# A change to a kernel

A Trainium2 kernel in Tile for eight cores. Each change is traced through the code before it is run; then its result is given, and at the end why.

## The inputs

From the reference program:

~~~python
D_MODEL = 1024
BATCH = 1
SEQ = 256
DEPTH = 2
GRID_W = 64
CTX_LEN = 256
MIX_WIDTH = 2 * D_MODEL
SSD_WIDTH = D_MODEL
SSD_HEAD_DIM = 64
SSD_HEADS = SSD_WIDTH // SSD_HEAD_DIM
SSD_GROUPS = 2
SSD_HPG = SSD_HEADS // SSD_GROUPS
SSD_STATE = 128
SSD_CHUNK = 128
CONV_K = 3
CONV_CH = SSD_WIDTH + 2 * SSD_GROUPS * SSD_STATE
GLA_HEADS = 4
GLA_V_WIDTH = MIX_WIDTH - SSD_WIDTH
GLA_K_WIDTH = GLA_V_WIDTH // 2
GLA_DK = GLA_K_WIDTH // GLA_HEADS
GLA_DV = GLA_V_WIDTH // GLA_HEADS
GLA_GATE_RANK = 16
GLA_GATE_NORM = 16.0
GLA_CHUNK = 64
D_FF = 4 * D_MODEL
EPS = 1e-6
IN_COLS = (2 * SSD_WIDTH + 2 * SSD_GROUPS * SSD_STATE + 2 * SSD_HEADS
           + 2 * GLA_K_WIDTH + 2 * GLA_V_WIDTH + 2 * GLA_GATE_RANK)
kernel_name = 'hybrid_ssd_gla_prefix_dit_block'
_drawn_inputs = setup_float32
def setup_float32(seed: int = 0) -> dict:
    key = jax.random.key(0)
    ks = jax.random.split(key, 24)
    D = D_MODEL
    f32 = jnp.float32
    def nrm(k, shape, scale):
        return jax.random.normal(k, shape, f32) * scale
    dt0 = jnp.exp(jax.random.uniform(ks[10], (DEPTH, 2, SSD_HEADS), f32)
                  * (math.log(0.1) - math.log(0.001)) + math.log(0.001))
    return {
        'x': nrm(ks[0], (BATCH, SEQ, D), 1.0),
        'c': nrm(ks[1], (BATCH, D), 1.0),
        'ctx': nrm(ks[2], (BATCH, CTX_LEN, D), 1.0),
        'c_ctx': nrm(ks[3], (D,), 1.0),
        'w_ada': nrm(ks[4], (DEPTH, D, 6 * D), 0.5 * D ** -0.5),
        'b_ada': nrm(ks[5], (DEPTH, 6 * D), 0.02),
        'norm1_g': 1.0 + nrm(ks[6], (DEPTH, D), 0.02),
        'w_in': nrm(ks[7], (DEPTH, D, IN_COLS), D ** -0.5),
        'conv_w': nrm(ks[8], (DEPTH, CONV_K, CONV_K, CONV_CH), 1.0 / CONV_K),
        'conv_b': nrm(ks[9], (DEPTH, CONV_CH), 0.02),
        'dt_bias': dt0 + jnp.log(-jnp.expm1(-dt0)),
        'a_log': jnp.log(jax.random.uniform(ks[11], (DEPTH, 2, SSD_HEADS), f32, minval=1.0, maxval=16.0)),
        'd_skip': 1.0 + nrm(ks[12], (DEPTH, 2, SSD_HEADS), 0.02),
        'ssd_norm_g': 1.0 + nrm(ks[13], (DEPTH, SSD_WIDTH), 0.02),
        'gla_w2': nrm(ks[14], (DEPTH, 2, GLA_GATE_RANK, GLA_K_WIDTH), GLA_GATE_RANK ** -0.5),
        'gla_b2': nrm(ks[15], (DEPTH, 2, GLA_K_WIDTH), 0.02),
        'gla_norm_g': 1.0 + nrm(ks[16], (DEPTH, GLA_DV), 0.02),
        'w_out': nrm(ks[17], (DEPTH, MIX_WIDTH, D), MIX_WIDTH ** -0.5),
        'norm2_g': 1.0 + nrm(ks[18], (DEPTH, D), 0.02),
        'w_ff1': nrm(ks[19], (DEPTH, D, D_FF), D ** -0.5),
        'w_ff2': nrm(ks[20], (DEPTH, D_FF, D), D_FF ** -0.5),
        'final_norm_g': 1.0 + nrm(ks[21], (D,), 0.02),
    }
def setup_float32(seed=0):
    import zlib
    import numpy as np
    out = dict(_drawn_inputs(seed))
    spreads = {}
    factors = {'norm1_g': 4.978,
     'conv_b': 26.261,
     'd_skip': 200.0,
     'ssd_norm_g': 52.018,
     'gla_b2': 8.0,
     'gla_norm_g': 26.95,
     'norm2_g': 12.348,
     'final_norm_g': 20.732}
    for name, (base, spread) in spreads.items():
        noise = np.random.default_rng([zlib.crc32(name.encode()), seed]).standard_normal(out[name].shape)
        drawn = base * np.exp(spread * noise) if base else spread * noise
        out[name] = __import__('jax').numpy.asarray(drawn.astype(out[name].dtype))
    for name, factor in factors.items():
        out[name] = (out[name] * factor).astype(out[name].dtype)
    return out
def setup_inputs():
    return {k: jnp.asarray(v).astype(jnp.bfloat16) for k, v in setup_float32(0).items()}
~~~

## The kernel

This version passes the check below. Parts that the changes do not touch are left out, as marked.

~~~python
import numpy as np
import ml_dtypes
from concourse import mybir
import concourse.bass as bass
BF = mybir.dt.bfloat16
F32 = mybir.dt.float32
U8 = mybir.dt.uint8
AF = mybir.ActivationFunctionType
OP = mybir.AluOpType
AX = mybir.AxisListType
G8 = [list(range(8))]
EPS = 1e-6
CORES = ("core_a", "core_b", "hbm")
def input_shard_spec():
    return {
        "x": (None, CORES, None),
        "ctx": (None, CORES, None),
        "dt_bias": (None, None, CORES),
        "a_log": (None, None, CORES),
        "d_skip": (None, None, CORES),
        "gla_w2": (None, None, None, ("core_a", "core_b")),
        "gla_b2": (None, None, ("core_a", "core_b")),
        "w_ff1": (None, None, CORES),
        "w_ff2": (None, CORES, None),
    }
def _consts():
    rm = np.ones((128, 256), np.float32)
    rm[:, ::64] = 0.0
    p = np.arange(128)
    im = (p[:, None] % 64 == np.arange(64)[None, :]).astype(np.float32)
    sel = np.zeros((128, 2, 128), np.float32)
    sel[0, 0, :] = 1.0
    sel[64, 1, :] = 1.0
    cf = np.concatenate([rm, im, sel.reshape(128, 256)], axis=1)
    ident = np.eye(128, dtype=np.float32)
    ones = np.ones((128, 128), np.float32)
    ms = np.zeros((128, 2, 64), np.float32)
    j = p[:, None] % 64
    i = np.arange(64)[None, :]
    ms[:, 0] = i >= j
    ms[:, 1] = i <= j
    cb = np.concatenate([ident, ones, ms.reshape(128, 128)], axis=1).astype(ml_dtypes.bfloat16)
    mg = np.zeros((128, 2, 128), np.uint8)
    ii = np.arange(128)[None, :]
# ... lines 45 to 48 left out
    return cf, cb, mg.reshape(128, 256)
def bc(ap, axis, n):
    a = ap.unsqueeze(axis)
    s = list(a.shape)
    s[axis] = n
    return a.broadcast_to(s)
def kernel(tc, ins, outs):
    nc = tc.nc
    V, S_, P_, T_ = nc.vector, nc.scalar, nc.gpsimd, nc.tensor
    out = outs[0]
    NOSYNC = mybir.DependencyInfo(mybir.DependencyClass.NoSync, mybir.DependencyReason.DATA)
    def after(a, b, why):
        tc.add_manual_dep(a.ins, b.ins.name, NOSYNC, reason=why)
    last_mm = {}
    def mm(t, o, lhsT, rhs, start, stop):
        i = T_.matmul(o, lhsT, rhs, start=start, stop=stop, skip_group_check=True)
        if id(t) in last_mm:
            after(i, last_mm[id(t)][0], "bank order")
        last_mm[id(t)] = (i, t)
        return i
    cf, cb, mg = _consts()
    d_cf = nc.inline_tensor(cf, name="own_cf")
    d_cb = nc.inline_tensor(cb, name="own_cb")
    d_mg = nc.inline_tensor(mg, name="own_mg")
    with tc.sbuf_pool(name="per", bufs=1) as per, tc.sbuf_pool(name="wk", bufs=2) as wk, \
            tc.psum_pool(name="ps", bufs=8) as pp:
        def PT(shape, dt, name):
            return per.tile(shape, dt, name=name, tag=name)
        OWN = ("raw", "xbc", "actC", "zr", "ug", "pay", "rec", "Hb", "Sb")
        def WT(shape, dt, name):
            nb = int(np.prod(shape[1:])) * (4 if dt == F32 else 2)
            if name.startswith(OWN):
                return wk.tile(shape, dt, name=name, tag=name, bufs=1)
            if nb <= 512:
                return wk.tile(shape, dt, name=name, tag=name, bufs=2)
            tag, b = ("k1", 13) if nb <= 1024 else ("k2", 7) if nb <= 2048 else ("k4", 3)
            return wk.tile(shape, dt, name=name, tag=tag, bufs=b)
        def PS(name, dt=F32):
            return pp.tile([128, 512], dt, name=name, tag="ps")
        pid = nc.sync.partition_id()
        rows2 = PT([128, 128], BF, "rows2")
        rows1 = PT([128, 128], BF, "rows1")
        V.memset(rows2[:], 0.0)
        cF = PT([128, 576], F32, "cF")
        cB = PT([128, 384], BF, "cB")
        cM = PT([128, 256], U8, "cM")
        S_.dma_start(out=cB[:], in_=d_cb[:, :])
        nc.sync.dma_start(out=rows2[88:96, :], in_=ins["c"][0, :].rearrange("(k p) -> k p", p=128))
        nc.sync.dma_start(out=rows2[96:104, :], in_=ins["c_ctx"][:].rearrange("(k p) -> k p", p=128))
        xt = PT([64, 1024], BF, "xt")
        S_.dma_start(out=xt[0:32, :], in_=ins["ctx"][0, :, :])
        S_.dma_start(out=xt[32:64, :], in_=ins["x"][0, :, :])
        ident = cB[:, 0:128]
        ones = cB[:, 128:256]
        msk = cB[:, 256:384].rearrange("p (d i) -> p d i", d=2)
        rm = cF[:, 0:256]
        im = cF[:, 256:320]
        sel = cF[:, 320:576].rearrange("p (h m) -> p h m", h=2)
        mgl = cM[:].rearrange("p (d i) -> p d i", d=2)
        wada = []
        def load_ada(l, chs):
            if len(wada) == l:
                wada.append(PT([128, 8, 6, 128], BF, "wada"))
            for ch in chs:
                nc.sync.dma_start(
                    out=wada[l][:, :, ch, :],
                    in_=ins["w_ada"][l, :, bass.ds(pid * 128 + ch * 1024, 128)].rearrange("(k p) n -> p k n", p=128))
        load_ada(0, (0, 1))
        S_.dma_start(out=rows1[0:96, :], in_=ins["b_ada"][:, :].rearrange("l (k p) -> (l k) p", p=128))
        S_.dma_start(out=rows1[96:112, :], in_=ins["norm1_g"][:, :].rearrange("l (k p) -> (l k) p", p=128))
        S_.dma_start(out=rows1[112:128, :], in_=ins["norm2_g"][:, :].rearrange("l (k p) -> (l k) p", p=128))
        S_.dma_start(out=rows2[0:8, :], in_=ins["final_norm_g"][:].rearrange("(k p) -> k p", p=128))
        nc.sync.dma_start(out=rows2[8:10, :], in_=ins["ssd_norm_g"][:, bass.ds(pid * 128, 128)])
        nc.sync.dma_start(out=rows2[10:12, :], in_=ins["gla_norm_g"][:, bass.ds((pid % 2) * 128, 128)])
        rows3 = PT([64, 128], BF, "rows3")
        for t, base in enumerate((0, 1024, 1280)):
            offs = pid * 128 if t == 0 else (pid // 4) * 128 + base
            for l in range(2):
                r0 = (l * 3 + t) * 9
                nc.sync.dma_start(out=rows3[r0:r0 + 9, :],
                                  in_=ins["conv_w"][l, :, :, bass.ds(offs, 128)].rearrange("a b n -> (a b) n"))
            nc.sync.dma_start(out=rows2[12 + 2 * t:14 + 2 * t, :], in_=ins["conv_b"][:, bass.ds(offs, 128)])
        S_.dma_start(out=rows2[20:24, :], in_=ins["gla_b2"][:, :, :].rearrange("l d n -> (l d) n"))
        S_.dma_start(out=cF[:], in_=d_cf[:, :])
        S_.dma_start(out=cM[:], in_=d_mg[:, :])
        pb = PT([128, 3, 2, 2], BF, "pb")
        for i, nm in enumerate(("dt_bias", "a_log", "d_skip")):
            for h in range(2):
                S_.dma_start(out=pb[64 * h:64 * h + 64, i, :, :],
                             in_=ins[nm][:, :, h].unsqueeze(0).broadcast_to([64, 2, 2]),
                             allow_slow_non_contiguous=True)
        w2p = PT([32, 2, 2, 128], BF, "w2p")
        V.memset(w2p[:], 0.0)
        for d in range(2):
            S_.dma_start(out=w2p[16 * d:16 * d + 16, :, d, :],
                         in_=ins["gla_w2"][:, d, :, :].rearrange("l r n -> r l n"))
        SEC = {"z": 0, "xs": 1024, "B": 2048, "C": 2304, "q": 2592, "k": 3104, "v": 3616, "r": 4640}
        IDX = {n: i for i, n in enumerate(("xs", "B", "C", "z", "r", "k", "q", "v"))}
        win, wdt, wga, wdx = [], [], [], []
        def load_win(l):
            win.append([PT([128, 8, 128], BF, f"win{n}") for n in IDX])
            wdt.append(PT([128, 8, 2, 2], BF, "wdt"))
            wga.append(PT([128, 8, 32], BF, "wga"))
            wdx.append(PT([128, 8, 2, 128], BF, "wdx"))
            src = ins["w_in"][l, :, :].rearrange("(k p) n -> p k n", p=128)
            for n, i in IDX.items():
                if n in ("B", "C"):
                    off = (pid // 4) * 128 + SEC[n]
                elif n in ("q", "k"):
                    off = (pid // 2) * 128 + SEC[n]
                else:
                    off = pid * 128 + SEC[n]
                nc.sync.dma_start(out=win[l][i][:], in_=src[:, :, bass.ds(off, 128)])
                if n == "r":
                    for d in range(2):
                        nc.sync.dma_start(out=wdt[l][:, :, d, :], in_=src[:, :, bass.ds(pid * 2 + 2560 + 16 * d, 2)],
                                          allow_slow_non_contiguous=True)
                    nc.sync.dma_start(out=wga[l][:], in_=src[:, :, 5664:5696])
                    P_.tensor_copy(out=wdx[l][:].rearrange("p k d (h i) -> p (k d h) i", h=2),
                                   in_=bc(wdt[l][:].rearrange("p k d h -> p (k d h)"), 2, 64))
        wout = []
        wf1, wf2 = [], []
        def load_wout(l):
            wout.append([PT([128, 8, 1024], BF, f"wout{j}") for j in range(2)])
            for j in range(2):
                nc.sync.dma_start(out=wout[l][j][:],
                                  in_=ins["w_out"][l, j * 1024:(j + 1) * 1024, :].rearrange("(k p) n -> p k n", p=128))
        def load_rest(l):
            wf1.append(PT([128, 8, 512], BF, "wf1"))
            wf2.append(PT([128, 4, 1024], BF, "wf2"))
            nc.sync.dma_start(out=wf1[l][:], in_=ins["w_ff1"][l, :, :].rearrange("(k p) n -> p k n", p=128))
            nc.sync.dma_start(out=wf2[l][:], in_=ins["w_ff2"][l, :, :].rearrange("(k p) n -> p k n", p=128))
        load_win(0)
        load_ada(0, (2, 3, 4, 5))
        load_wout(0)
        load_rest(0)
        def allgather(dst, src, pat, stream, sizes=None):
            with tc.collective(replica_groups=G8, shared_outs=[dst[:]], sems=1, stream=stream) as cc:
                (rs,) = cc.sems
                inc = cc.remote_dma_broadcast_einops(dst[:], src[:], remote_sem=rs, repeat=pat, sizes=sizes)
                cc.wait_inc(rs, inc, acquire=[dst[:]])
        def alltoall(pairs, stream):
            with tc.collective(replica_groups=G8, shared_outs=[d[:] for d, _ in pairs], sems=1, stream=stream) as cc:
                (rs,) = cc.sems
                inc = 0
                for d, sr in pairs:
                    inc += cc.remote_dma_broadcast_einops(d[:], sr[:], remote_sem=rs, rearrange="R p S f -> S p R f")
                cc.wait_inc(rs, inc, acquire=[d[:] for d, _ in pairs])
        def transp(rows, n, name, dt=F32):
            ps = pp.tile([128, 128], BF, name="psT", tag="ps")
            T_.transpose(ps[:, 0:n], rows[0:n, :], ident[0:n, 0:n])
            t = PT([128, n], dt, name)
            V.tensor_copy(out=t[:], in_=ps[:, 0:n])
            return t
        p2 = transp(rows2, 104, "p2")
        p1 = transp(rows1, 128, "p1")
        p3 = transp(rows3, 54, "p3")
        cs = PT([128, 16], BF, "cs")
        S_.activation(out=cs[:], in_=p2[:, 88:104], func=AF.Silu)
        csv = cs[:].rearrange("p (s k) -> p s k", s=2)
        hres = [PT([128, 8, 32], F32, f"h{s}") for s in range(2)]
        psx = pp.tile([128, 8, 64], BF, name="psx", tag="ps")
        for k in range(8):
            T_.transpose(psx[:, k, :], xt[:, k * 128:(k + 1) * 128], ident[0:64, 0:64])
        for s in range(2):
            V.tensor_copy(out=hres[s][:], in_=psx[:, :, 32 * s:32 * s + 32])
        mod = [PT([128, 6, 8, 2], F32, f"mod{l}") for l in range(2)]
        def ada(l, chs, key):
            n = len(chs)
            ps = PS("psada")
            pv = ps[:, 0:2 * n].rearrange("p (c s) -> p c s", s=2)
            for ci, ch in enumerate(chs):
                for k in range(8):
                    mm(ps, pv[:, ci, :], wada[l][:, k, ch, :], csv[:, :, k], k == 0, k == 7)
            own = PT([128, n * 2], F32, "adao" + key)
            V.tensor_copy(out=own[:], in_=ps[:, 0:2 * n])
            return own
        def ada_fin(l, chs, allv):
            for ci, ch in enumerate(chs):
                V.tensor_tensor(out=mod[l][:, ch, :, :], in0=allv(ci),
                                in1=bc(p1[:, l * 48 + ch * 8:l * 48 + ch * 8 + 8], 2, 2), op=OP.add)
        gsc = {}
        def mkG(l, which):
            base = 96 + 16 * which + 8 * l
            ch = 1 if which == 0 else 4
            t = PT([128, 8, 2], F32, f"G{l}{which}")
            t1 = PT([128, 8, 2], F32, f"Gt{l}{which}")
            V.tensor_scalar(out=t1[:], in0=mod[l][:, ch, :, :], scalar1=1.0, scalar2=None, op0=OP.add)
            V.tensor_tensor(out=t[:], in0=t1[:], in1=bc(p1[:, base:base + 8], 2, 2), op=OP.mult)
            gsc[l, which] = t
        own = ada(0, (0, 1), "a")
        ga_ = PT([128, 8, 4], F32, "adaga")
        allgather(ga_, own, "R p f -> S p R f", "ada")
        gv = ga_[:].rearrange("p k (c s) -> p k c s", s=2)
        ada_fin(0, (0, 1), lambda ci: gv[:, :, ci, :])
        mkG(0, 0)
        diag = [PT([128, 3, 9, 128], BF, f"diag{l}") for l in range(2)]
        dskd = [PT([128, 2, 128], BF, f"dskd{l}") for l in range(2)]
        pbf = PT([128, 3, 2, 2], F32, "pbf")
        V.tensor_copy(out=pbf[:], in_=pb[:])
        for l in range(2):
            for t in range(3):
                for tap in range(9):
                    c0 = (l * 3 + t) * 9 + tap
                    V.tensor_scalar(out=diag[l][:, t, tap, :], in0=ident, scalar1=p3[:, c0:c0 + 1], scalar2=None, op0=OP.mult)
            for d in range(2):
                V.tensor_scalar(out=dskd[l][:, d, :], in0=ident, scalar1=pbf[:, 2, l, d:d + 1], scalar2=None, op0=OP.mult)
        aneg = PT([128, 2, 2], F32, "aneg")
        S_.activation(out=aneg[:], in_=pbf[:, 1, :, :], func=AF.Exp)
        V.tensor_scalar(out=aneg[:], in0=aneg[:], scalar1=-1.0, scalar2=None, op0=OP.mult)
        epsd = PT([128, 1], F32, "epsd")
        V.memset(epsd[:], EPS)
        xbds = [PT([128, 4, 128], BF, f"xbd{s}") for s in range(2)]
        vbds = [PT([128, 2, 2, 128], BF, f"vbd{s}") for s in range(2)]
        attms = [PT([128, 2, 2, 128], BF, f"attm{s}") for s in range(2)]
        for t in xbds + vbds + attms:
            P_.memset(t[:], 0.0)
        def rms(h, key):
            sq = WT([128, 8, 32], BF, "nsq")
            S_.activation(out=sq[:], in_=h[:], func=AF.Square)
            ps = PS("psn")
            for k in range(8):
                mm(ps, ps[:, 0:32], ones, sq[:, k, :], k == 0, k == 7)
            ln = WT([128, 32], F32, "nln")
            S_.activation(out=ln[:], in_=ps[:, 0:32], func=AF.Ln, scale=1.0 / 1024, bias=epsd[:])
            rs = WT([128, 32], F32, "nrs")
            S_.activation(out=rs[:], in_=ln[:], func=AF.Exp, scale=-0.5)
            hn = WT([128, 8, 32], F32, "nhn")
            V.tensor_tensor(out=hn[:], in0=h[:], in1=bc(rs[:], 1, 8), op=OP.mult)
            return hn
        def norm_mod(s, l, which, key):
            hn = rms(hres[s], key)
            si = 1 - s
            sh = mod[l][:, 0 if which == 0 else 3, :, si]
            h2 = WT([128, 8, 32], F32, "nh2")
            V.tensor_tensor(out=h2[:], in0=hn[:], in1=bc(gsc[l, which][:, :, si], 2, 32), op=OP.mult)
            u = WT([128, 8 * 32], BF, "nu")
            V.tensor_tensor(out=u[:].rearrange("p (k t) -> p k t", k=8), in0=h2[:], in1=bc(sh, 2, 32), op=OP.add)
            ug = WT([128, 8, 256], BF, "ug%d" % s)
            allgather(ug, u, "R p (k t) -> S p k (R t)", s, dict(k=8))
            return ug
        def kview(ug, k):
            return ug[:, k, :]
        TAPS = {0: [4, 3, 5], 1: [4, 0, 1, 2, 3, 5, 6, 7, 8]}
        def proj(l, ug, name, ps, off):
            o = ps[:, off:off + 256]
            for k in range(8):
                mm(ps, o, win[l][IDX[name]][:, k, :], kview(ug, k), k == 0, k == 7)
        def phaseA(l, s, ug, full):
            r = {}
            names = ("xs", "B", "C") if full else ("xs", "B")
            raw = WT([128, 3, 256], BF, "raw%d" % s)
            act = WT([128, 2, 4, 2, 64], BF, "xbc%d" % s)
            actC = WT([128, 256], BF, "actC%d" % s)
            for t, n in enumerate(names):
                ps = PS("psraw")
                proj(l, ug, n, ps, 0)
                nc.any.tensor_copy(out=raw[:, t, :], in_=ps[:, 0:256])
            silus = []
            for t, n in enumerate(names):
                ps = PS("pscv")
                taps = TAPS[s]
                nr = 1 if s == 0 else 4
                ncol = 256 // nr
                iv = raw[:, t, :].rearrange("p (r c) -> p r c", r=nr)
                ov = ps[:, 0:256].rearrange("p (r c) -> p r c", r=nr)
                for i, tap in enumerate(taps):
                    dr, dc = tap // 3 - 1, tap % 3 - 1
                    r0, r1 = max(0, -dr), nr - max(0, dr)
                    c0, c1 = max(0, -dc), ncol - max(0, dc)
                    mm(ps, ov[:, r0:r1, c0:c1], diag[l][:, t, tap, :],
                       iv[:, r0 + dr:r1 + dr, c0 + dc:c1 + dc], i == 0, i == len(taps) - 1)
                bcol = p2[:, 12 + 2 * t + l:13 + 2 * t + l]
                if t < 2:
                    silus.append(S_.activation(out=act[:, t, :, :, :], in_=bc(ps[:, 0:256].rearrange("p (c i) -> p c i", c=4), 2, 2),
                                               func=AF.Silu, bias=bcol))
                else:
                    silus.append(S_.activation(out=actC[:], in_=ps[:, 0:256], func=AF.Silu, bias=bcol))
            r["act"] = act
            r["actC"] = actC
            if full:
                zr = WT([128, 2, 256], BF, "zr%d" % s)
                ps = PS("pszr")
                proj(l, ug, "z", ps, 0)
                proj(l, ug, "r", ps, 256)
                silus.append(S_.activation(out=zr[:].rearrange("p a t -> p (a t)"), in_=ps[:], func=AF.Silu))
                r["zr"] = zr
            r["silus"] = silus
            return r
        def softparts(ps_x, bias_bc, name, s, first_after):
            x = WT([128, 2, 256], F32, "sx" + name)
            V.tensor_tensor(out=x[:], in0=ps_x, in1=bias_bc, op=OP.add)
            a = WT([128, 2, 256], F32, "sa" + name)
            i = S_.activation(out=a[:], in_=x[:], func=AF.Abs)
            for f in first_after:
                after(i, f, "act table phase")
            S_.activation(out=a[:], in_=a[:], func=AF.Exp, scale=-1.0)
            S_.activation(out=a[:], in_=a[:], func=AF.Ln, bias=1.0)
            return x, a
        def phaseB(l, s, ug, A_, full, init, first_after):
            act = A_["act"]
            xsT = act[:, 0, :, 0, :]
            CT = A_["actC"][:]
            dup = lambda t, c: act[:, t, c, :, :].rearrange("p a i -> p (a i)")
            res = {}
            psd = PS("psdt")
            for d in range(2):
                o = psd[:, d * 256:(d + 1) * 256]
                for k in range(8):
                    mm(psd, o, wdx[l][:, k, d, :], kview(ug, k), k == 0, k == 7)
            x, ln = softparts(psd[:].rearrange("p (d t) -> p d t", d=2), bc(pbf[:, 0, l, :], 2, 256), "d", s, first_after)
            cd = WT([128, 2, 2, 256], F32, "cd")
            V.scalar_tensor_tensor(out=cd[:, 0, :, :], in0=x[:], scalar=0.0, in1=ln[:], op0=OP.max, op1=OP.add)
            V.tensor_tensor_scan(out=cd[:, 1, 0, :], data0=rm, data1=cd[:, 0, 0, :], initial=0.0, op0=OP.mult, op1=OP.add)
            V.tensor_tensor_scan(out=cd[:, 1, 1, ::-1], data0=rm, data1=cd[:, 0, 1, ::-1], initial=0.0, op0=OP.mult, op1=OP.add)
            cum = cd[:, 1, :, :]
            psg = PS("psga")
            og_ = psg[0:32, 0:256]
            for k in range(8):
                mm(psg, og_, wga[l][:, k, :], kview(ug, k), k == 0, k == 7)
            gab = WT([32, 256], BF, "gab")
            nc.any.tensor_copy(out=gab[:], in_=psg[0:32, 0:256])
            psl = PS("psla")
            for d in range(2):
                mm(psl, psl[:, d * 256:(d + 1) * 256], w2p[:, l, d, :], gab[:], True, True)
            b2 = p2[:, 20 + 2 * l:22 + 2 * l]
            xg, lg = softparts(psl[:].rearrange("p (d t) -> p d t", d=2), bc(b2, 2, 256), "g", s, first_after)
            la = WT([128, 2, 256], F32, "la")
            V.scalar_tensor_tensor(out=la[:], in0=xg[:], scalar=0.0, in1=lg[:], op0=OP.min, op1=OP.subtract)
            bcu = WT([128, 2, 256], F32, "bcu")
            V.tensor_tensor_scan(out=bcu[:, 0, :], data0=rm, data1=la[:, 0, :], initial=0.0, op0=OP.mult, op1=OP.add)
            V.tensor_tensor_scan(out=bcu[:, 1, ::-1], data0=rm, data1=la[:, 1, ::-1], initial=0.0, op0=OP.mult, op1=OP.add)
            psk = PS("pskq")
            proj(l, ug, "k", psk, 0)
            if full:
                proj(l, ug, "q", psk, 256)
            kb = WT([128, 256], BF, "kb")
            nc.any.tensor_copy(out=kb[:], in_=psk[:, 0:256])
            psv = PS("psv")
            for m in range(2):
                for k in range(8):
                    mm(psv, psv[:, m * 128:(m + 1) * 128], ug[:, k, m * 128:(m + 1) * 128],
                       win[l][IDX["v"]][:, k, :], k == 0, k == 7)
            vv = psv[:, 0:256].rearrange("p (m n) -> p m n", m=2)
            vbd = vbds[s]
# ... lines 394 to 442 left out
            for d in range(2):
# ... lines 444 to 446 left out
                H = init[0][d][0] if init else None
                entry[d][cs_[d][0]] = init[0][d][1] if init else None
                for i, c in enumerate(cs_[d][:nst]):
# ... lines 450 to 460 left out
                    H = Hn
# ... lines 462 to 479 left out
            pskt = pp.tile([128, 512], BF, name="pskt", tag="ps")
# ... lines 481 to 487 left out
            for d in range(2):
# ... lines 489 to 491 left out
                H = init[1][d][0] if init else None
                gentry[d][cs_[d][0]] = init[1][d][1] if init else None
                for i, c in enumerate(cs_[d][:nst]):
# ... lines 495 to 503 left out
                    H = Hn
# ... lines 505 to 511 left out
            D = WT([128, 2, 4, 64], F32, "D")
# ... lines 513 to 516 left out
            E = WT([128, 2, 4, 64], BF, "E")
            for d in range(2):
                S_.activation(out=E[:, d, :, :], in_=D[:, d, :, :], func=AF.Exp, scale=aneg[:, l, d:d + 1])
            F = WT([128, 2, 256], BF, "F")
# ... lines 521 to 530 left out
            M = WT([128, 2, 4, 64], BF, "M")
# ... lines 532 to 605 left out
            return res
        def outproj(l, s, rec):
            si = 1 - s
            rec, rf = rec
            ss = WT([128, 6, 32], F32, "oss")
            V.tensor_reduce(out=ss[:, 0:2, :], in_=rf[:, :, 0:32].rearrange("p (g s) t -> p g t s", g=2), axis=AX.X, op=OP.add)
            V.tensor_reduce(out=ss[:, 2:6, :], in_=rf[:, :, 32:64].rearrange("p (g s) t -> p g t s", g=4), axis=AX.X, op=OP.add)
            lns = WT([128, 6, 32], F32, "olns")
            S_.activation(out=lns[:, 0:2, :], in_=ss[:, 0:2, :], func=AF.Ln, scale=1.0 / 512, bias=epsd[:])
            S_.activation(out=lns[:, 2:6, :], in_=ss[:, 2:6, :], func=AF.Ln, scale=1.0 / 256, bias=epsd[:])
            rs = WT([128, 6, 32], F32, "ors")
            S_.activation(out=rs[:], in_=lns[:], func=AF.Exp, scale=-0.5)
            hn = WT([128, 2, 8, 32], BF, "ohn")
            V.tensor_tensor(out=hn[:, 0, :, :].rearrange("p (g s) t -> p g s t", g=2),
                            in0=rec[:, :, 0:32].rearrange("p (g s) t -> p g s t", g=2), in1=bc(rs[:, 0:2, :], 2, 4), op=OP.mult)
            V.tensor_tensor(out=hn[:, 1, :, :].rearrange("p (g s) t -> p g s t", g=4),
                            in0=rec[:, :, 32:64].rearrange("p (g s) t -> p g s t", g=4), in1=bc(rs[:, 2:6, :], 2, 2), op=OP.mult)
            ps = PS("psop")
            for ct in range(8):
                for j in range(2):
                    for r in range(8):
                        mm(ps, ps[:, ct * 32:(ct + 1) * 32], wout[l][j][:, r, ct * 128:(ct + 1) * 128], hn[:, j, r, :],
                           j == 0 and r == 0, j == 1 and r == 7)
            resid(l, s, ps, 2)
        def resid(l, s, ps, ch):
            si = 1 - s
            tmp = WT([128, 8, 32], F32, "rtmp")
            V.tensor_tensor(out=tmp[:], in0=ps[:, 0:256].rearrange("p (k t) -> p k t", k=8), in1=bc(mod[l][:, ch, :, si], 2, 32), op=OP.mult)
            V.tensor_tensor(out=hres[s][:], in0=hres[s][:], in1=tmp[:], op=OP.add)
        def ffn(l, s):
            u2 = norm_mod(s, l, 1, "f")
            hid = WT([128, 4, 256], BF, "hid")
            for ct in range(4):
                ps = PS("psf1")
                o = ps[:, 0:256]
                for k in range(8):
                    mm(ps, o, wf1[l][:, k, ct * 128:(ct + 1) * 128], kview(u2, k), k == 0, k == 7)
                rl = WT([128, 256], BF, "rl")
                S_.activation(out=rl[:], in_=ps[:, 0:256], func=AF.Relu)
                V.tensor_tensor(out=hid[:, ct, :], in0=rl[:], in1=ps[:, 0:256], op=OP.mult)
            snd = WT([128, 8, 256], BF, "fsnd")
            sv = snd[:].rearrange("p r (c t) -> p c r t", c=8)
            for c2 in range(4):
                ps = PS("psf2")
                for ci in range(2):
                    ct = 2 * c2 + ci
                    for k in range(4):
                        mm(ps, ps[:, ci * 256:(ci + 1) * 256], wf2[l][:, k, ct * 128:(ct + 1) * 128], hid[:, k, :], k == 0, k == 3)
                nc.any.tensor_copy(out=sv[:, 2 * c2:2 * c2 + 2, :, :], in_=ps[:].rearrange("p (c r t) -> p c r t", c=2, r=8))
            rcv = WT([128, 8, 256], BF, "frcv")
            alltoall([(rcv, snd)], s)
            ps = PS("psrs")
            for r in range(8):
                mm(ps, ps[:, 0:256], ident, rcv[:, r, :], r == 0, r == 7)
            resid(l, s, ps, 5)
        ug = [norm_mod(s, 0, 0, "u") for s in range(2)]
        A0 = [phaseA(0, s, ug[s], True) for s in range(2)]
        allsil = A0[0]["silus"] + A0[1]["silus"]
        r0 = phaseB(0, 0, ug[0], A0[0], True, None, allsil)
        r1 = phaseB(0, 1, ug[1], A0[1], True, r0["fin"], allsil)
        own = PT([128, 20], F32, "adao2")
        oa = ada(0, (2, 3, 4, 5), "b")
        load_ada(1, range(6))
        load_win(1)
        ob = ada(1, range(6), "c")
        V.tensor_copy(out=own[:, 0:8], in_=oa[:])
        V.tensor_copy(out=own[:, 8:20], in_=ob[:])
        gb_ = PT([128, 8, 20], F32, "adagb")
        allgather(gb_, own, "R p f -> S p R f", "ada")
        gv2 = gb_[:].rearrange("p k (c s) -> p k c s", s=2)
        ada_fin(0, (2, 3, 4, 5), lambda ci: gv2[:, :, ci, :])
        ada_fin(1, range(6), lambda ci: gv2[:, :, 4 + ci, :])
        mkG(0, 1)
        mkG(1, 0)
        mkG(1, 1)
        outproj(0, 0, r0["rec"])
        ffn(0, 0)
        outproj(0, 1, r1["rec"])
        ffn(0, 1)
        load_wout(1)
        load_rest(1)
        ugc = norm_mod(0, 1, 0, "u")
        Ac = phaseA(1, 0, ugc, False)
        rc = phaseB(1, 0, ugc, Ac, False, None, Ac["silus"])
        ugl = norm_mod(1, 1, 0, "u")
        Al = phaseA(1, 1, ugl, True)
        rl_ = phaseB(1, 1, ugl, Al, True, rc["fin"], Al["silus"])
        outproj(1, 1, rl_["rec"])
        ffn(1, 1)
        hn = rms(hres[1], "fin")
        fo = PT([128, 8 * 32], BF, "fo")
        V.tensor_tensor(out=fo[:].rearrange("p (k t) -> p k t", k=8), in0=hn[:], in1=bc(p2[:, 0:8], 2, 32), op=OP.mult)
        fg = PT([128, 8, 256], BF, "fg")
        allgather(fg, fo, "R p (k t) -> S p k (R t)", 1, dict(k=8))
        for m in range(2):
            ps = pp.tile([128, 1024], BF, name="psout", tag="ps")
# ... lines 702 to 708 left out
~~~

## The check

Each version is built for the chip and then run in the instruction-level simulator with its race detector on. The run must end, and the outputs must be finite and agree with the reference within bounds. A version can fail by a data race, a semaphore race, a deadlock, NaN or inf, wrong values, a read of memory that it has not written, or a refusal by the build. The simulator fills memory that was never written with NaN and refuses most reads of bytes that still belong to an earlier tile. Tile gives a tile its slot at its first write; tiles of one tag take their slots in the order in which the code first writes them, while other ready work may be reordered; a deadlock over slots is found when the kernel is built.

## Change 1, to the kernel above

~~~diff
--- before.py
+++ after.py
@@ -15,6 +15,11 @@
     return {
         "x": (None, CORES, None),
         "ctx": (None, CORES, None),
+        "c": (None, CORES),
+        "c_ctx": (CORES,),
+        "w_ada": (None, CORES, None),
+        "ssd_norm_g": (None, CORES),
+        "gla_norm_g": (None, "hbm"),
         "dt_bias": (None, None, CORES),
         "a_log": (None, None, CORES),
         "d_skip": (None, None, CORES),
@@ -86,18 +91,22 @@
         def PS(name, dt=F32):
             return pp.tile([128, 512], dt, name=name, tag="ps")
         pid = nc.sync.partition_id()
-        rows2 = PT([128, 128], BF, "rows2")
+        SYNC = mybir.DependencyInfo(mybir.DependencyClass.Sync, mybir.DependencyReason.DATA)
+        def hold(i, prev):
+            tc.add_manual_dep(i.ins, prev.ins.name, SYNC, reason="paced load")
         rows1 = PT([128, 128], BF, "rows1")
-        V.memset(rows2[:], 0.0)
+        rows2 = PT([32, 128], BF, "rows2")
+        rows3 = PT([64, 128], BF, "rows3")
         cF = PT([128, 576], F32, "cF")
         cB = PT([128, 384], BF, "cB")
         cM = PT([128, 256], U8, "cM")
-        S_.dma_start(out=cB[:], in_=d_cb[:, :])
-        nc.sync.dma_start(out=rows2[88:96, :], in_=ins["c"][0, :].rearrange("(k p) -> k p", p=128))
-        nc.sync.dma_start(out=rows2[96:104, :], in_=ins["c_ctx"][:].rearrange("(k p) -> k p", p=128))
+        csr = PT([128, 2], BF, "csr")
+        nc.sync.dma_start(out=csr[:, 0:1], in_=ins["c"][:, :].rearrange("o p -> p o"), allow_slow_non_contiguous=True)
+        nc.sync.dma_start(out=csr[:, 1:2], in_=ins["c_ctx"][:].unsqueeze(1), allow_slow_non_contiguous=True)
         xt = PT([64, 1024], BF, "xt")
         S_.dma_start(out=xt[0:32, :], in_=ins["ctx"][0, :, :])
         S_.dma_start(out=xt[32:64, :], in_=ins["x"][0, :, :])
+        S_.dma_start(out=cB[:], in_=d_cb[:, :])
         ident = cB[:, 0:128]
         ones = cB[:, 128:256]
         msk = cB[:, 256:384].rearrange("p (d i) -> p d i", d=2)
@@ -105,83 +114,96 @@
         im = cF[:, 256:320]
         sel = cF[:, 320:576].rearrange("p (h m) -> p h m", h=2)
         mgl = cM[:].rearrange("p (d i) -> p d i", d=2)
-        wada = []
-        def load_ada(l, chs):
-            if len(wada) == l:
-                wada.append(PT([128, 8, 6, 128], BF, "wada"))
-            for ch in chs:
-                nc.sync.dma_start(
-                    out=wada[l][:, :, ch, :],
-                    in_=ins["w_ada"][l, :, bass.ds(pid * 128 + ch * 1024, 128)].rearrange("(k p) n -> p k n", p=128))
-        load_ada(0, (0, 1))
-        S_.dma_start(out=rows1[0:96, :], in_=ins["b_ada"][:, :].rearrange("l (k p) -> (l k) p", p=128))
-        S_.dma_start(out=rows1[96:112, :], in_=ins["norm1_g"][:, :].rearrange("l (k p) -> (l k) p", p=128))
-        S_.dma_start(out=rows1[112:128, :], in_=ins["norm2_g"][:, :].rearrange("l (k p) -> (l k) p", p=128))
-        S_.dma_start(out=rows2[0:8, :], in_=ins["final_norm_g"][:].rearrange("(k p) -> k p", p=128))
-        nc.sync.dma_start(out=rows2[8:10, :], in_=ins["ssd_norm_g"][:, bass.ds(pid * 128, 128)])
-        nc.sync.dma_start(out=rows2[10:12, :], in_=ins["gla_norm_g"][:, bass.ds((pid % 2) * 128, 128)])
-        rows3 = PT([64, 128], BF, "rows3")
-        for t, base in enumerate((0, 1024, 1280)):
-            offs = pid * 128 if t == 0 else (pid // 4) * 128 + base
-            for l in range(2):
-                r0 = (l * 3 + t) * 9
-                nc.sync.dma_start(out=rows3[r0:r0 + 9, :],
-                                  in_=ins["conv_w"][l, :, :, bass.ds(offs, 128)].rearrange("a b n -> (a b) n"))
-            nc.sync.dma_start(out=rows2[12 + 2 * t:14 + 2 * t, :], in_=ins["conv_b"][:, bass.ds(offs, 128)])
-        S_.dma_start(out=rows2[20:24, :], in_=ins["gla_b2"][:, :, :].rearrange("l d n -> (l d) n"))
-        S_.dma_start(out=cF[:], in_=d_cf[:, :])
-        S_.dma_start(out=cM[:], in_=d_mg[:, :])
+        wada = {}
+        lastload = []
+        def load_ada(l, part):
+            lo, hi, tg = (0, 2048, "wadaA") if part == 0 else (2048, 6144, "wadaB")
+            wada[l, part] = PT([128, hi - lo], BF, tg)
+            for c0 in range(lo, hi, 2048):
+                i = nc.sync.dma_start(out=wada[l, part][:, c0 - lo:c0 - lo + 2048], in_=ins["w_ada"][l, :, c0:c0 + 2048])
+                lastload.append(i)
+        load_ada(0, 0)
+        pid = nc.sync.partition_id()
+        P_.dma_start(out=rows1[0:96, :], in_=ins["b_ada"][:, :].rearrange("l (k p) -> (l k) p", p=128))
+        P_.dma_start(out=rows1[96:112, :], in_=ins["norm1_g"][:, :].rearrange("l (k p) -> (l k) p", p=128))
+        P_.dma_start(out=rows1[112:128, :], in_=ins["norm2_g"][:, :].rearrange("l (k p) -> (l k) p", p=128))
+        nc.sync.dma_start(out=rows3[0:18, :], in_=ins["conv_w"][:, :, :, bass.ds(pid * 128, 128)].rearrange("l a b n -> (l a b) n"))
+        offg = (pid // 4) * 128
+        for t, base in ((1, 1024), (2, 1280)):
+            nc.sync.dma_start(out=rows3[18 * t:18 * t + 18, :],
+                              in_=ins["conv_w"][:, :, :, bass.ds(offg + base, 128)].rearrange("l a b n -> (l a b) n"))
+        def small_loads():
+            P_.dma_start(out=rows2[0:8, :], in_=ins["final_norm_g"][:].rearrange("(k p) -> k p", p=128))
+            P_.dma_start(out=rows2[8:10, :], in_=ins["ssd_norm_g"][:, :])
+            P_.dma_start(out=rows2[10:12, :], in_=ins["gla_norm_g"][:, :])
+            P_.dma_start(out=rows2[18:22, :], in_=ins["gla_b2"][:, :, :].rearrange("l d n -> (l d) n"))
+            for t, base in enumerate((0, 1024, 1280)):
+                offs = pid * 128 if t == 0 else (pid // 4) * 128 + base
+                nc.sync.dma_start(out=rows2[12 + 2 * t:14 + 2 * t, :], in_=ins["conv_b"][:, bass.ds(offs, 128)])
+            P_.dma_start(out=cF[:], in_=d_cf[:, :])
+            P_.dma_start(out=cM[:], in_=d_mg[:, :])
+            for i, nm in enumerate(("dt_bias", "a_log", "d_skip")):
+                for h in range(2):
+                    P_.dma_start(out=pb[64 * h:64 * h + 64, i, :, :],
+                                 in_=ins[nm][:, :, h].unsqueeze(0).broadcast_to([64, 2, 2]),
+                                 allow_slow_non_contiguous=True)
+            for d in range(2):
+                P_.dma_start(out=w2p[16 * d:16 * d + 16, :, d, :],
+                             in_=ins["gla_w2"][:, d, :, :].rearrange("l r n -> r l n"))
         pb = PT([128, 3, 2, 2], BF, "pb")
-        for i, nm in enumerate(("dt_bias", "a_log", "d_skip")):
-            for h in range(2):
-                S_.dma_start(out=pb[64 * h:64 * h + 64, i, :, :],
-                             in_=ins[nm][:, :, h].unsqueeze(0).broadcast_to([64, 2, 2]),
-                             allow_slow_non_contiguous=True)
         w2p = PT([32, 2, 2, 128], BF, "w2p")
         V.memset(w2p[:], 0.0)
-        for d in range(2):
-            S_.dma_start(out=w2p[16 * d:16 * d + 16, :, d, :],
-                         in_=ins["gla_w2"][:, d, :, :].rearrange("l r n -> r l n"))
         SEC = {"z": 0, "xs": 1024, "B": 2048, "C": 2304, "q": 2592, "k": 3104, "v": 3616, "r": 4640}
         IDX = {n: i for i, n in enumerate(("xs", "B", "C", "z", "r", "k", "q", "v"))}
         win, wdt, wga, wdx = [], [], [], []
-        def load_win(l):
+        def win_alloc(l):
             win.append([PT([128, 8, 128], BF, f"win{n}") for n in IDX])
             wdt.append(PT([128, 8, 2, 2], BF, "wdt"))
             wga.append(PT([128, 8, 32], BF, "wga"))
             wdx.append(PT([128, 8, 2, 128], BF, "wdx"))
+        def load_win(l, names, held=None):
             src = ins["w_in"][l, :, :].rearrange("(k p) n -> p k n", p=128)
-            for n, i in IDX.items():
-                if n in ("B", "C"):
-                    off = (pid // 4) * 128 + SEC[n]
-                elif n in ("q", "k"):
-                    off = (pid // 2) * 128 + SEC[n]
-                else:
-                    off = pid * 128 + SEC[n]
-                nc.sync.dma_start(out=win[l][i][:], in_=src[:, :, bass.ds(off, 128)])
-                if n == "r":
+            for n in names:
+                if n == "dt":
                     for d in range(2):
-                        nc.sync.dma_start(out=wdt[l][:, :, d, :], in_=src[:, :, bass.ds(pid * 2 + 2560 + 16 * d, 2)],
-                                          allow_slow_non_contiguous=True)
-                    nc.sync.dma_start(out=wga[l][:], in_=src[:, :, 5664:5696])
+                        j = nc.sync.dma_start(out=wdt[l][:, :, d, :], in_=src[:, :, bass.ds(pid * 2 + 2560 + 16 * d, 2)],
+                                              allow_slow_non_contiguous=True)
+                        if held:
+                            hold(j, held)
                     P_.tensor_copy(out=wdx[l][:].rearrange("p k d (h i) -> p (k d h) i", h=2),
                                    in_=bc(wdt[l][:].rearrange("p k d h -> p (k d h)"), 2, 64))
+                    continue
+                if n == "ga":
+                    j = nc.sync.dma_start(out=wga[l][:], in_=src[:, :, 5664:5696])
+                else:
+                    if n in ("B", "C"):
+                        off = (pid // 4) * 128 + SEC[n]
+                    elif n in ("q", "k"):
+                        off = (pid // 2) * 128 + SEC[n]
+                    else:
+                        off = pid * 128 + SEC[n]
+                    j = nc.sync.dma_start(out=win[l][IDX[n]][:], in_=src[:, :, bass.ds(off, 128)])
+                if held:
+                    hold(j, held)
         wout = []
         wf1, wf2 = [], []
         def load_wout(l):
             wout.append([PT([128, 8, 1024], BF, f"wout{j}") for j in range(2)])
             for j in range(2):
-                nc.sync.dma_start(out=wout[l][j][:],
-                                  in_=ins["w_out"][l, j * 1024:(j + 1) * 1024, :].rearrange("(k p) n -> p k n", p=128))
+                for q in range(4):
+                    nc.sync.dma_start(out=wout[l][j][:, 2 * q:2 * q + 2, :],
+                                      in_=ins["w_out"][l, j * 1024 + q * 256:j * 1024 + (q + 1) * 256, :].rearrange("(k p) n -> p k n", p=128))
         def load_rest(l):
             wf1.append(PT([128, 8, 512], BF, "wf1"))
             wf2.append(PT([128, 4, 1024], BF, "wf2"))
-            nc.sync.dma_start(out=wf1[l][:], in_=ins["w_ff1"][l, :, :].rearrange("(k p) n -> p k n", p=128))
-            nc.sync.dma_start(out=wf2[l][:], in_=ins["w_ff2"][l, :, :].rearrange("(k p) n -> p k n", p=128))
-        load_win(0)
-        load_ada(0, (2, 3, 4, 5))
-        load_wout(0)
-        load_rest(0)
+            for q in range(2):
+                nc.sync.dma_start(out=wf1[l][:, 4 * q:4 * q + 4, :],
+                                  in_=ins["w_ff1"][l, q * 512:(q + 1) * 512, :].rearrange("(k p) n -> p k n", p=128))
+            for q in range(2):
+                nc.sync.dma_start(out=wf2[l][:, 2 * q:2 * q + 2, :],
+                                  in_=ins["w_ff2"][l, q * 256:(q + 1) * 256, :].rearrange("(k p) n -> p k n", p=128))
+        win_alloc(0)
+        load_win(0, ("xs", "B", "C"))
         def allgather(dst, src, pat, stream, sizes=None):
             with tc.collective(replica_groups=G8, shared_outs=[dst[:]], sems=1, stream=stream) as cc:
                 (rs,) = cc.sems
@@ -200,33 +222,51 @@
             t = PT([128, n], dt, name)
             V.tensor_copy(out=t[:], in_=ps[:, 0:n])
             return t
-        p2 = transp(rows2, 104, "p2")
-        p1 = transp(rows1, 128, "p1")
-        p3 = transp(rows3, 54, "p3")
-        cs = PT([128, 16], BF, "cs")
-        S_.activation(out=cs[:], in_=p2[:, 88:104], func=AF.Silu)
-        csv = cs[:].rearrange("p (s k) -> p s k", s=2)
+        epsd = PT([128, 1], F32, "epsd")
+        V.memset(epsd[:], EPS)
+        cs = PT([128, 2], BF, "cs")
+        isil = S_.activation(out=cs[:], in_=csr[:], func=AF.Silu)
+        xsq = WT([64, 1024], BF, "xsq")
+        xss = PT([64, 1], F32, "xss")
+        V.scalar_tensor_tensor(out=xsq[:], in0=xt[:], scalar=1.0, in1=xt[:], op0=OP.mult, op1=OP.mult, accum_out=xss[:])
+        xln = PT([64, 1], F32, "xln")
+        i = S_.activation(out=xln[:], in_=xss[:], func=AF.Ln, scale=1.0 / 1024, bias=epsd[0:64, :])
+        after(i, isil, "table phase")
+        xrs = PT([64, 1], F32, "xrs")
+        S_.activation(out=xrs[:], in_=xln[:], func=AF.Exp, scale=-0.5)
+        xh = WT([64, 1024], BF, "xh")
+        V.tensor_scalar(out=xh[:], in0=xt[:], scalar1=xrs[:], scalar2=None, op0=OP.mult)
+        psh = pp.tile([128, 8, 64], BF, name="psh", tag="ps")
+        for k in range(8):
+            T_.transpose(psh[:, k, :], xh[:, k * 128:(k + 1) * 128], ident[0:64, 0:64])
+        ugn = []
+        for s in range(2):
+            u = WT([128, 8 * 32], BF, "nu")
+            iu = V.tensor_copy(out=u[:].rearrange("p (k t) -> p k t", k=8), in_=psh[:, :, 32 * s:32 * s + 32])
+            ug = WT([128, 8, 256], BF, "ug%d" % s)
+            allgather(ug, u, "R p (k t) -> S p k (R t)", s, dict(k=8))
+            ugn.append(ug)
+        load_win(0, ("k", "ga", "dt", "z", "r", "q", "v"), iu)
+        load_ada(0, 1)
         hres = [PT([128, 8, 32], F32, f"h{s}") for s in range(2)]
         psx = pp.tile([128, 8, 64], BF, name="psx", tag="ps")
         for k in range(8):
             T_.transpose(psx[:, k, :], xt[:, k * 128:(k + 1) * 128], ident[0:64, 0:64])
-        for s in range(2):
-            V.tensor_copy(out=hres[s][:], in_=psx[:, :, 32 * s:32 * s + 32])
         mod = [PT([128, 6, 8, 2], F32, f"mod{l}") for l in range(2)]
-        def ada(l, chs, key):
-            n = len(chs)
+        def ada(l, part, key):
+            n = 16 if part == 0 else 32
             ps = PS("psada")
-            pv = ps[:, 0:2 * n].rearrange("p (c s) -> p c s", s=2)
-            for ci, ch in enumerate(chs):
-                for k in range(8):
-                    mm(ps, pv[:, ci, :], wada[l][:, k, ch, :], csv[:, :, k], k == 0, k == 7)
-            own = PT([128, n * 2], F32, "adao" + key)
+            for t in range(n):
+                mm(ps, ps[:, 2 * t:2 * t + 2], wada[l, part][:, t * 128:(t + 1) * 128], cs[:], True, True)
+            own = PT([128, 2 * n], F32, "adao" + key)
             V.tensor_copy(out=own[:], in_=ps[:, 0:2 * n])
-            return own
-        def ada_fin(l, chs, allv):
-            for ci, ch in enumerate(chs):
-                V.tensor_tensor(out=mod[l][:, ch, :, :], in0=allv(ci),
-                                in1=bc(p1[:, l * 48 + ch * 8:l * 48 + ch * 8 + 8], 2, 2), op=OP.add)
+            g = WT([128, 8, 2 * n], F32, "adag")
+            allgather(g, own, "R p f -> S p R f", "ada")
+            c0, c1 = (0, 2) if part == 0 else (2, 6)
+            sm = WT([128, 2 * n], F32, "adas")
+            V.tensor_reduce(out=sm[:], in_=g[:].rearrange("p r f -> p f r"), axis=AX.X, op=OP.add)
+            V.tensor_tensor(out=mod[l][:, c0:c1, :, :], in0=sm[:].rearrange("p (c k s) -> p c k s", c=c1 - c0, s=2),
+                            in1=bc(p1[:, l * 48 + c0 * 8:l * 48 + c1 * 8].rearrange("p (c k) -> p c k", k=8), 3, 2), op=OP.add)
         gsc = {}
         def mkG(l, which):
             base = 96 + 16 * which + 8 * l
@@ -236,12 +276,18 @@
             V.tensor_scalar(out=t1[:], in0=mod[l][:, ch, :, :], scalar1=1.0, scalar2=None, op0=OP.add)
             V.tensor_tensor(out=t[:], in0=t1[:], in1=bc(p1[:, base:base + 8], 2, 2), op=OP.mult)
             gsc[l, which] = t
-        own = ada(0, (0, 1), "a")
-        ga_ = PT([128, 8, 4], F32, "adaga")
-        allgather(ga_, own, "R p f -> S p R f", "ada")
-        gv = ga_[:].rearrange("p k (c s) -> p k c s", s=2)
-        ada_fin(0, (0, 1), lambda ci: gv[:, :, ci, :])
+        p1 = transp(rows1, 128, "p1")
+        ada(0, 0, "a")
         mkG(0, 0)
+        for s in range(2):
+            for k in range(8):
+                V.tensor_scalar(out=ugn[s][:, k, :], in0=ugn[s][:, k, :], scalar1=gsc[0, 0][:, k, 1 - s:2 - s],
+                                scalar2=mod[0][:, 0, k, 1 - s:2 - s], op0=OP.mult, op1=OP.add)
+        small_loads()
+        p3 = transp(rows3, 54, "p3")
+        p2 = transp(rows2, 22, "p2")
+        for s in range(2):
+            V.tensor_copy(out=hres[s][:], in_=psx[:, :, 32 * s:32 * s + 32])
         diag = [PT([128, 3, 9, 128], BF, f"diag{l}") for l in range(2)]
         dskd = [PT([128, 2, 128], BF, f"dskd{l}") for l in range(2)]
         pbf = PT([128, 3, 2, 2], F32, "pbf")
@@ -249,15 +295,13 @@
         for l in range(2):
             for t in range(3):
                 for tap in range(9):
-                    c0 = (l * 3 + t) * 9 + tap
+                    c0 = t * 18 + l * 9 + tap
                     V.tensor_scalar(out=diag[l][:, t, tap, :], in0=ident, scalar1=p3[:, c0:c0 + 1], scalar2=None, op0=OP.mult)
             for d in range(2):
                 V.tensor_scalar(out=dskd[l][:, d, :], in0=ident, scalar1=pbf[:, 2, l, d:d + 1], scalar2=None, op0=OP.mult)
         aneg = PT([128, 2, 2], F32, "aneg")
         S_.activation(out=aneg[:], in_=pbf[:, 1, :, :], func=AF.Exp)
         V.tensor_scalar(out=aneg[:], in0=aneg[:], scalar1=-1.0, scalar2=None, op0=OP.mult)
-        epsd = PT([128, 1], F32, "epsd")
-        V.memset(epsd[:], EPS)
         xbds = [PT([128, 4, 128], BF, f"xbd{s}") for s in range(2)]
         vbds = [PT([128, 2, 2, 128], BF, f"vbd{s}") for s in range(2)]
         attms = [PT([128, 2, 2, 128], BF, f"attm{s}") for s in range(2)]
@@ -371,7 +415,7 @@
             psl = PS("psla")
             for d in range(2):
                 mm(psl, psl[:, d * 256:(d + 1) * 256], w2p[:, l, d, :], gab[:], True, True)
-            b2 = p2[:, 20 + 2 * l:22 + 2 * l]
+            b2 = p2[:, 18 + 2 * l:20 + 2 * l]
             xg, lg = softparts(psl[:].rearrange("p (d t) -> p d t", d=2), bc(b2, 2, 256), "g", s, first_after)
             la = WT([128, 2, 256], F32, "la")
             V.scalar_tensor_tensor(out=la[:], in0=xg[:], scalar=0.0, in1=lg[:], op0=OP.min, op1=OP.subtract)
@@ -658,24 +702,21 @@
             for r in range(8):
                 mm(ps, ps[:, 0:256], ident, rcv[:, r, :], r == 0, r == 7)
             resid(l, s, ps, 5)
-        ug = [norm_mod(s, 0, 0, "u") for s in range(2)]
+        load_wout(0)
+        load_rest(0)
+        ug = ugn
         A0 = [phaseA(0, s, ug[s], True) for s in range(2)]
         allsil = A0[0]["silus"] + A0[1]["silus"]
         r0 = phaseB(0, 0, ug[0], A0[0], True, None, allsil)
         r1 = phaseB(0, 1, ug[1], A0[1], True, r0["fin"], allsil)
-        own = PT([128, 20], F32, "adao2")
-        oa = ada(0, (2, 3, 4, 5), "b")
-        load_ada(1, range(6))
-        load_win(1)
-        ob = ada(1, range(6), "c")
-        V.tensor_copy(out=own[:, 0:8], in_=oa[:])
-        V.tensor_copy(out=own[:, 8:20], in_=ob[:])
-        gb_ = PT([128, 8, 20], F32, "adagb")
-        allgather(gb_, own, "R p f -> S p R f", "ada")
-        gv2 = gb_[:].rearrange("p k (c s) -> p k c s", s=2)
-        ada_fin(0, (2, 3, 4, 5), lambda ci: gv2[:, :, ci, :])
-        ada_fin(1, range(6), lambda ci: gv2[:, :, 4 + ci, :])
+        ada(0, 1, "b")
         mkG(0, 1)
+        load_ada(1, 0)
+        load_ada(1, 1)
+        win_alloc(1)
+        load_win(1, ("xs", "B", "C", "k", "ga", "dt", "z", "r", "q", "v"))
+        ada(1, 0, "c")
+        ada(1, 1, "d")
         mkG(1, 0)
         mkG(1, 1)
         outproj(0, 0, r0["rec"])
~~~

### Trace

1. Hunks in order.
- Shard spec: `c`, `c_ctx`, `w_ada` (on K), `ssd_norm_g` and `gla_norm_g` become per-core shards.
- Loads: `rows2` shrinks to 32 rows without its memset; `csr` is new; `rows3` is reordered; `cB` moves after `xt`; the small loads move to the gpsimd queue inside `small_loads`.
- `load_ada`: tags `wadaA` and `wadaB`, keyed by `(l, part)`.
- `load_win` takes a list of names and an optional `held`; `win_alloc` is split off; `wout`, `wf1` and `wf2` load in pieces.
- Prologue: the layer 0 norm is computed token-major (`xsq`, `xss`, `xh`, `psh`), gathered unmodulated, and modulated in place in `ugn`.
- `ada`: partial products, a gather of partials into `adag` (tags k1 and k2), and a sum.
- Column moves: `p2` has 22 columns, gla_b2 sits at 18, and conv taps are at `t*18+l*9+tap`.
- Tail: `ugn` replaces the two `norm_mod` calls; the layer 1 ada runs in two parts.

2. Do the shards select the same data? `CORES` is (core_a, core_b, hbm), and `gla_w2` split on (core_a, core_b) pairs with `(pid // 2) * 128` for q and k. So pid = 4a + 2b + hbm, and hbm = pid % 2. Old gla_norm_g offset: `(pid % 2) * 128`; "hbm" gives the same 128 columns. `ssd_norm_g` over CORES equals `pid * 128`. Local shapes are [2,128] and [2,128], which fit rows 8:10 and 10:12. `c` is local [1,128], rearranged to [128,1], and `c_ctx[:].unsqueeze(1)` is [128,1]. These agree.

3. Without the memset, is every row that is transposed also written? `transp(rows2, 22)` reads rows 0:22. Writes: 0:8, 8:10, 10:12, then 12:14, 14:16, 16:18 for t=0,1,2, and 18:22. That is all 22. For `rows3`, 54 rows are read and 0:18, 18:36, 36:54 are written. `rows1` has 0:96, 96:112, 112:128. No unwritten byte is read.

4. Do the columns match their readers? conv_w merges (l a b), so row 18t + 9l + tap; for t=2, l=1, tap=8 this is 53, and the reader's `t * 18 + l * 9 + tap` gives 53. gla_b2 rows are l*2+d from 18; the reader takes `p2[:, 18 + 2 * l:20 + 2 * l]`, so 20:22 for l=1. conv_b stays at 12+2t+l. The old c columns 88:104 were read only by the removed `cs`. Lines of phaseB that read the norm gains are left out, but rows 8:12 did not move.

5. Is the split-K ada the same sum? Each core holds 128 rows of K. For part 0, t=0..15 multiplies `wada[l, part][:, t*128:(t+1)*128]` [128,128] by `cs` [128,2] into columns 2t:2t+2. t=0 writes 0:2, t=7 writes 14:16, t=15 writes 30:32. Each has start True and stop True. The start clears has_written bits over the bank but not data, as the Trainium skill's PSUM page states, so earlier finished columns survive. For part 1, t=31 writes 62:64. One bank suffices.

6. The gather puts [128, 2n] from each rank in `g[:, R, :]`, `tensor_reduce` over "p f r" sums the innermost r = 8, and the output is F32. With t = c*8+k, `sm` reads as (c k s): 2·8·2 = 32 and 4·8·2 = 64, as required. Bias: `p1[:, l*48+c0*8 : l*48+c1*8]` as (c k), broadcast on axis 3 to 2. For l=1, part 1 this is 64:96, matching the rows1 layout. s=0 is c and s=1 is c_ctx, as in `csv`.

7. Can the gather target a rotating slot safely? `g` is 8·32·4 = 1024 bytes (k1) or 8·64·4 = 2048 bytes (k2). `frcv`, 4096 bytes in k4, is already a rotating target declared through `shared_outs`, and `g` uses `allgather` with `shared_outs=[dst[:]]` and `acquire=[dst[:]]`. Every core runs the same program, so slots coincide. The wait sits before the reduce through `acquire`.

8. Is the token-major norm right? `xsq` = xt·1·xt with accumulator `xss` [64,1] F32; both SBUF inputs start at partition 0, so no quadrant difference arises. Whether the accumulator sums or applies op1 is not shown; the name and the scale 1/1024 that follows need a sum. The accumulator is F32, so low-precision accumulation does not arise. Ln with scale 1/1024 and bias `epsd[0:64, :]`, whose memset now precedes it, then Exp at -0.5, is rsqrt per token. `xh` [64,1024] is written before 8 transposes into `psh` [128,8,64] BF, 1024 bytes, one bank. Transpose output dtype equals input dtype.

9. Is the modulation equal to the old one? `u` holds (k, 32 tokens), gathered to [128, 8, 256]. The in-place operation for s=0, k=0 uses `gsc[0, 0][:, 0, 1:2]` and `mod[0][:, 0, 0, 1:2]`; for s=1, k=7 it uses `[:, 7, 0:1]`. This is si = 1 - s, as in `norm_mod`. Both pointer scalars are F32, which satisfies the one-dtype rule for two pointer scalars. Input and output patterns are identical, not shifted, so the two-port hazard of partial overlap does not arise. There is one extra bf16 rounding of the normalized values, about 2^-9 relative, comparable with roundings already present in `nu`.

10. Does `hold` create a cycle? The held window loads wait on `iu` of s=1. `iu` needs `psh`, hence `xh`, `xt`, `cB` (scalar queue), and the ACT chain behind `isil`, which needs `csr` (sync queue, issued first). None depends on a held load. `wdx` on gpsimd waits for `wdt` only. The layer 1 call of load_win passes no `held`, so layer 1 is unpaced.

11. Slots: `wadaA` for l=1 waits for the matmuls of `ada(0, 0)`, and `wadaB` for those of `ada(0, 1, "b")`, which precedes both loads in code. `ada(1, ...)` follows. In k2, `xsq` and `xh` are released in the prologue; the later `adag` of "b" and "d" depend on nothing first written after them. PSUM order is psh, psx, psT for p1, psada, psT, psT. `psx` waits for the `hres` copies after `mkG(0, 0)`, holding one of eight banks, and those copies need only `psx`. No cycle appears.

12. Moved reads: `small_loads` is called after `pb` and `w2p` exist; the zeroing of `w2p` precedes its DMAs, a tracked overlap. `hres` is written before its first read in `outproj(0, 0)`. `p1` is written before `ada(0, 0, "a")`. `wout` pieces cover k 0:2 to 6:8, wf1 0:4 and 4:8, wf2 0:2 and 2:4; row ranges match.

13. Space: wada stays at 4096 + 8192 = 12288 bytes. Removed: `adaga` 128, `adagb` 640, four small ada tiles 176, and 328 from p2. Added: ada tiles 768 and `adas` 2·256. Growth is near zero. The total cannot be formed with lines left out.

14. Queue legality: the moved DMAs on gpsimd neither transpose nor cast; source and destination dtypes match, and PSUM is untouched.

15. No fault was found. The riskiest new access is the in-place write of `ugn` over a remotely filled buffer; `cc.wait_inc(rs, inc, acquire=[dst[:]])` closes it before, and Tile's slot tracking on `ug%d` after. Residual doubt lies in the accumulator form of `scalar_tensor_tensor` and the extra rounding. The forecast is a pass.

Verdict before the run: it passes the check (chance of passing: 77 in 100).

### Result

The version passed the check.

## Why change 1 passed

A near version produced NaN or inf:

~~~text
concourse.bass_interp.WorkerFailure: Worker process crashed during simulation: 1 (exit code 1), 2 (exit code 1), 3 (exit code 1), 4 (exit code 1), 5 (exit code 1), 7 (exit code 1), 8 (exit code 1)
Worker 1 raised bass_rust.NonfiniteError: psT_281 has 256 nan elements, 8.333333333333332%
(The other workers' errors are in this exception's `raised`, and on stderr.)
~~~

From that version to this one:

~~~diff
--- before.py
+++ after.py
@@ -137,5 +137,5 @@
             P_.dma_start(out=rows2[8:10, :], in_=ins["ssd_norm_g"][:, :])
             P_.dma_start(out=rows2[10:12, :], in_=ins["gla_norm_g"][:, :])
-            P_.dma_start(out=rows2[20:24, :], in_=ins["gla_b2"][:, :, :].rearrange("l d n -> (l d) n"))
+            P_.dma_start(out=rows2[18:22, :], in_=ins["gla_b2"][:, :, :].rearrange("l d n -> (l d) n"))
             for t, base in enumerate((0, 1024, 1280)):
                 offs = pid * 128 if t == 0 else (pid // 4) * 128 + base
@@ -286,5 +286,5 @@
         small_loads()
         p3 = transp(rows3, 54, "p3")
-        p2 = transp(rows2, 24, "p2")
+        p2 = transp(rows2, 22, "p2")
         for s in range(2):
             V.tensor_copy(out=hres[s][:], in_=psx[:, :, 32 * s:32 * s + 32])
@@ -296,5 +296,5 @@
             for t in range(3):
                 for tap in range(9):
-                    c0 = (l * 3 + t) * 9 + tap
+                    c0 = t * 18 + l * 9 + tap
                     V.tensor_scalar(out=diag[l][:, t, tap, :], in0=ident, scalar1=p3[:, c0:c0 + 1], scalar2=None, op0=OP.mult)
             for d in range(2):
@@ -416,5 +416,5 @@
             for d in range(2):
                 mm(psl, psl[:, d * 256:(d + 1) * 256], w2p[:, l, d, :], gab[:], True, True)
-            b2 = p2[:, 20 + 2 * l:22 + 2 * l]
+            b2 = p2[:, 18 + 2 * l:20 + 2 * l]
             xg, lg = softparts(psl[:].rearrange("p (d t) -> p d t", d=2), bc(b2, 2, 256), "g", s, first_after)
             la = WT([128, 2, 256], F32, "la")
~~~

The easiest place to break was the removed `V.memset(rows2[:], 0.0)`. In the kernel before the change it had zeroed rows that no load fills: conv_b ends at row 17 and gla_b2 began at row 20, so rows 18 and 19 were a hole that the transpose still read, as were rows 24 to 87.

This version closes the hole. final_norm_g fills 0:8, ssd_norm_g 8:10, gla_norm_g 10:12, conv_b 12:18 and `rows2[18:22, :]` takes gla_b2, so `transp(rows2, 22, "p2")` reads only written rows. The reader follows with `p2[:, 18 + 2 * l:20 + 2 * l]`.

The near version had dropped the memset too but kept `rows2[20:24, :]` and called `transp(rows2, 24, "p2")`. Two unwritten rows of 128 elements are 256, and 256 of 24 · 128 = 3072 is 8.333%, exactly the message for `psT_281`. The message gives no row, but of the printed `transp` calls only this one has 3072 elements. Its `b2` slice read columns 20:24, so the printed uses of `p2` never took the two bad columns; the non-finite check stopped the run on `psT_281`, the tile the transpose fills.

The near version had a second fault, which the message does not report. Its `rows3` loads already put a tap at row 18t + 9l + tap, but it still read column `(l * 3 + t) * 9 + tap`, so layer 0's B taps came from layer 1's xs rows 9 to 17. Those values are finite; the `c0` line of the diff mends them.

The deciding rule comes from the check: memory that was never written holds NaN. What a chip would do is not run.

The trace in hindsight. Step 3 decided it: it lists every `rows2` row from 0 to 21 against 22 transposed rows, and step 4 confirms that the gla_b2 reader moved along. No step that bears on the result is false; step 1 is loose, since the conv_b loads inside `small_loads` stay on `nc.sync`.

Step 8 left open whether the accumulator sums, and step 9 the extra bf16 rounding; the pass settles both for these inputs in the simulator. Step 7 rested partly on a guess: equal slots on all cores do not show that a peer's slot is free before the push arrives. Step 4 could not see the left-out readers of the norm gains. Step 15 named the in-place `ugn` write as riskiest, whereas the near version broke at the dropped memset.

To carry over. When a change removes a memset over a staging tile that many loads fill, list the rows each load writes against the rows the transpose reads, and move the reader's columns with them.
